# A change to a kernel

A Trainium2 kernel in raw Bass. Each change is traced through the code before it is run; then its result is given, and at the end why.

## The inputs

From the reference program:

~~~python
D_MODEL = 1024
BATCH = 1
SEQ = 512
DEPTH = 1
N_MEM = 256
RMS_EPS = 1e-6
GN_EPS = 1e-5
ATT_HEADS = 8
ATT_HEAD_DIM = 64
ATT_WIDTH = ATT_HEADS * ATT_HEAD_DIM
ROT_DIM = ATT_HEAD_DIM // 4
ROPE_THETA = 500000.0
DILATED_PATTERNS = ((128, 1), (512, 4), (2048, 16))
RET_HEADS = 4
RET_HEAD_DIM = 128
RET_WIDTH = RET_HEADS * RET_HEAD_DIM
RET_CHUNK = 128
RET_ROPE_THETA = 10000.0
MIX_WIDTH = ATT_WIDTH + RET_WIDTH
IN_PROJ_WIDTH = 3 * ATT_WIDTH + 4 * RET_WIDTH
XATT_HEADS = 4
XATT_HEAD_DIM = D_MODEL // XATT_HEADS
FFN_HIDDEN = -(-(8 * D_MODEL) // (3 * 256)) * 256
GRID_W = 64
CTX_LEN = 256
EPS = 1e-6
N_MOD = 6
GDN_HEADS = 8
GDN_DK = 128
GDN_DV = 128
GDN_CONV = 5
GDN_CHUNK = 64
DT_MIN = 0.001
DT_MAX = 0.1
GDN_QKV_W = GDN_HEADS * (2 * GDN_DK + GDN_DV)
MLA_HEADS = 8
MLA_Q_LORA = 384
MLA_KV_LORA = 256
MLA_NOPE = 128
MLA_ROPE = 64
MLA_V = 128
MLA_QK = MLA_NOPE + MLA_ROPE
Q_BLOCK = 128
ROPE_THETA_2 = 10000.0
ROPE_AXIS = MLA_ROPE // 2
D_FF = 4 * D_MODEL
def setup_inputs(seed=0):
    out = dict(first_inputs(seed))
    for name, value in second_inputs(seed + 1).items():
        if name != "x":
            out[name + "_2"] = value
    return out
def setup_inputs(seed=0):
    import zlib
    import numpy as np
    out = dict(_drawn_inputs(seed))
    spreads = {}
    factors = {'ret_gn_g': 2.725,
     'ctx_2': 5.697,
     'b_mod_2': 7.742,
     'norm_attn_2': 8.0,
     'norm_mlp_2': 8.0,
     'gdn_out_norm_2': 8.0,
     'mla_q_a_norm_2': 8.0,
     'mla_kv_a_norm_2': 8.0,
     'w_uq_2': 2.993,
     'q_norm_2': 8.0,
     'k_norm_2': 8.0}
    for name, (base, spread) in spreads.items():
        noise = np.random.default_rng([zlib.crc32(name.encode()), seed]).standard_normal(out[name].shape)
        drawn = base * np.exp(spread * noise) if base else spread * noise
        out[name] = jnp.asarray(drawn.astype(out[name].dtype))
    for name, factor in factors.items():
        out[name] = (out[name] * factor).astype(out[name].dtype)
    return out
~~~

## The kernel

This version passes the check below. Parts that the changes do not touch are left out, as marked.

~~~python
import numpy as np
import concourse.bass as bass
from concourse import mybir
from contextlib import ExitStack
F32 = mybir.dt.float32
F32R = mybir.dt.float32r
ALU = mybir.AluOpType
ACT = mybir.ActivationFunctionType
AX = mybir.AxisListType
MU, AD, SU, MAX = ALU.mult, ALU.add, ALU.subtract, ALU.max
NT = 512
NC = 256
NA = NT + NC
KT = 8
NEG = -1e30
K = 256
SBW = 206 * K
SMALL = {}
def _small_layout():
    at = 0
# ... lines 21 to 27 stand in the diff
NSMALL = _small_layout()
# ... lines 29 to 35 stand in the diff
        out[name] = at
        at += n
    return out
FAMILY = {**{tag: "norm" for tag in ("mix", "mem", "pm", "pf", "ctx", "pa", "pl")},
          **{tag: "end" for tag in ("p1", "p2", "p3")}, **{tag: "rot" for tag in ("qk", "rk", "lq", "lk")},
          **{tag: "split" for tag in ("o", "y", "y1", "y2", "m", "hx", "ml", "f", "f2", "act")},
          **{tag: "soft" for tag in ("x", "s")}}
# ... lines 43 to 49 stand in the diff
    def __init__(self):
        self.count, self.value, self.sems, self.live = {}, {}, {}, False
# ... lines 52 to 55 left out
    def named(self, name):
        part, _, what = name.rpartition("_")
# ... lines 58 to 60 left out
    def at(self, name, *key):
        if not self.live:
            return None, 0
        return self.sems[self.named(name)], self.value[(name,) + key]
    def up(self, name, *key, by=1):
        sem = self.named(name)
        n = self.count[sem] = self.count.get(sem, 0) + by
        if not self.live:
            assert (name,) + key not in self.value, (name, key)
            self.value[(name,) + key] = n
            return None, by
        assert self.value[(name,) + key] == n, (name, key)
        return self.sems[sem], by
    def land(self, name, *key):
        return self.up(name, *key, by=16)
class Quiet:
    def then_inc(self, sem, n):
        return self
QUIET = Quiet()
SETS = {ACT.Exp: "natural_log_exp_and_others", ACT.Ln: "natural_log_exp_and_others", ACT.Silu: "silu_and_others",
        ACT.Sigmoid: "sigmoid_and_others"}
class Engine:
    def __init__(self, e):
        self.e, self.seen, self.set = e, {}, None
    def wait_ge(self, sem, n):
        if self.e is not None and self.seen.get(sem.name, 0) < n:
            self.seen[sem.name] = n
            self.e.wait_ge(sem, n)
    def matmul(self, o, l, r, start, stop):
        return QUIET if self.e is None else self.e.matmul(o, l, r, start=start, stop=stop)
    def transpose(self, o, i, ident):
        return QUIET if self.e is None else self.e.transpose(o, i, ident)
    def act(self, o, i, f, scale=1.0, bias=0.0, acc=None):
        if self.e is None:
            return QUIET
        if f in SETS and self.set != SETS[f]:
            self.set = SETS[f]
            self.e.preload_act_table_set(self.set)
        if acc is None:
            return self.e.activation(o, i, f, bias=bias, scale=scale)
# ... lines 101 to 106 stand in the diff
        return QUIET if self.e is None else self.e.tensor_tensor(o, a, b, op)
    def ts(self, o, a, s1, op0, s2=None, op1=None):
        if self.e is None:
            return QUIET
        return self.e.tensor_scalar(o, a, s1, None, op0) if op1 is None else self.e.tensor_scalar(o, a, s1, s2, op0, op1)
    def stt(self, o, a, s, b, op0, op1):
        return QUIET if self.e is None else self.e.scalar_tensor_tensor(o, a, s, b, op0, op1)
# ... lines 114 to 119 left out
        return QUIET if self.e is None else self.e.tensor_reduce(o, i, AX.X, op, negate=negate)
# ... lines 121 to 126 left out
    def dma(self, o, i):
        return QUIET if self.e is None else self.e.dma_start(o, i)
def weave(*parts):
    parts = list(parts)
    while parts:
        for g in list(parts):
            if any(g is x for x in parts):
                try:
                    next(g)
                except StopIteration:
                    parts = [x for x in parts if x is not g]
def whole(g):
    for _ in g:
        pass
def program(nc, D, out):
    tally = Tally()
    at, up, land = tally.at, tally.up, tally.land
    with ExitStack() as ctx:
        with nc.sbuf_tensor("sb", [128, SBW], F32) as t:
            sb0 = t[:, 0:1]
        rounded = {}
        for o in [*range(0, 64 * K, 1024), *range(64 * K, SBW, 512)]:
            n = 1024 if o < 64 * K else 512
            with ExitStack() as st:
                if o:
                    st.enter_context(nc.sbuf_tensor(f"below{o}", [128, o], F32))
                rounded[o] = st.enter_context(nc.sbuf_tensor(f"r{o}", [128, n], F32R))[:, 0:1], n
# ... lines 154 to 156 left out
        def S(o, *dims, p=0, n=128):
            return bass.AP(sb0.tensor, p * SBW + o, [[SBW, n]] + dims_of(dims))
        def R(o, *dims, p=0, n=128):
            o0 = o - o % (1024 if o < 64 * K else 512)
            t, width = rounded[o0]
            return bass.AP(t.tensor, p * width + o - o0, [[width, n]] + dims_of(dims))
        def P(o, *dims, p=0, n=128):
            return bass.AP(ps0.tensor, p * 4096 + o, [[4096, n]] + dims_of(dims))
        SLOT = [i * 4 * K for i in range(6)]
        HI = [24 * K, 28 * K]
        XT, HT = 32 * K, 48 * K
        c = 64 * K
        CO = placed(C0, c)
# ... lines 170 to 172 left out
        EPS6, EPS5, NEGA = c, c + 1, c + 2
# ... lines 174 to 177 left out
        W = 68 * K
        assert c + 64 <= W
        IDN, ONES = S(CO["ident"], 128), S(CO["ones"], 128)
        def sm(name, k=0, p=0, n=128):
            return S(SM + SMALL[name] + k, 1, p=p, n=n)
        chunks, CI, slot_of, turn = [], {}, {}, [0, 0]
        def chunk(key, src, cols, two=False, after=()):
            i = len(chunks)
            if two:
                raw, lo = turn[1] % 3, 3 + turn[1] % 2
                turn[1] += 1
            else:
                raw = lo = turn[0] % 6
                turn[0] += 1
            chunks.append(dict(src=src, cols=cols, raw=SLOT[raw], lo=SLOT[lo], hi=HI[i % 2], slot=raw,
                               raw_after=slot_of.get(raw), lo_after=slot_of.get(lo), after=after))
            slot_of[raw] = slot_of[lo] = i
            CI.setdefault(key, []).append(i)
# ... lines 196 to 214 left out
        for k0 in (0, 11):
# ... lines 216 to 220 left out
        for h in range(8):
            for i in range(3):
# ... lines 223 to 229 stand in the diff
        for mt in range(8):
            columns("w_gate", [mt])
# ... lines 232 to 235 left out
        for k0 in (0, 16):
# ... lines 237 to 268 left out
        BK = {}
        free = {b: [] for b in range(8)}
# ... lines 271 to 274 left out
        def project(e, cs, kts, pieces, every=0, M=128):
            k0 = 0
            for c in cs:
                w, kn = chunks[c], min(8, kts - k0)
# ... lines 279 to 317 left out
        def sums_pe(e, tag, bank, n=NT, kts=KT):
# ... lines 319 to 327 left out
        def squares_act(e, tag, src, events, n=NT, kts=KT):
# ... lines 329 to 334 left out
        def root_act(e, tag, dst, n=NT, dim=1024, last=KT - 1, events=()):
# ... lines 336 to 343 left out
        def scaled_dve(e, tag, gain, row, lo, before=()):
# ... lines 345 to 373 left out
        RET = [("w_rq", rqT, i) for i in range(4)] + [("w_rk", rkT, i) for i in range(4)]
# ... lines 375 to 418 left out
        def rotate_dve(e, tag, i, bank, o, tmp, tables, n=NT, parts=128, before=()):
            cos, sin = tables
            e.wait_ge(*at(tag + "_pm", i))
            for x in before:
                e.wait_ge(*at(*x))
            e.tt(S(tmp, n, n=parts), P(bank * 512, n, n=parts), S(sin, n, n=parts), MU).then_inc(*up(tag + "_t", i))
            e.tt(S(o, n, n=parts), S(o, n, n=parts), S(cos, n, n=parts), MU).then_inc(*up(tag + "_c", i))
            e.wait_ge(*at(tag + "_c", i))
            e.tt(S(o, n, n=parts), S(o, n, n=parts), S(tmp, n, n=parts), AD).then_inc(*up(tag + "_rot", i))
# ... lines 428 to 439 left out
            def take():
                ring[0] += 1
                return (ring[0] - 1) % 2
# ... lines 443 to 508 left out
        ST = [T0 + 5120 + i * 64 for i in range(4)]
# ... lines 510 to 519 left out
            def take():
                ring[0] += 1
                return 4 + (ring[0] - 1) % 2
# ... lines 523 to 662 left out
            def take():
                ring[0] += 1
                return (ring[0] - 1) % 4
# ... lines 666 to 742 left out
            def turned(nb):
                e.wait_ge(*at("r_t", nb))
                for j in range(4):
                    e.wait_ge(*at("rg_ev", j))
                    e.stt(S(yT + (4 + j) * NT + nb * 128, 128), P(BK["r_t", nb] * 512 + j * 128, 128), sm("ret_gn_g", j),
                          S(rgT + j * NT + nb * 128, 128), MU, MU).then_inc(*up("r_y", nb, j))
# ... lines 749 to 829 left out
        def end_dve(e, got, tag, keys, Z, row, gain, added=None, filler=None):
# ... lines 831 to 883 left out
        XST = [T0 + 3072 + i * 4 for i in range(8)]
# ... lines 885 to 1052 left out
            def take():
                ring[0] += 1
                return (ring[0] - 1) % 4
# ... lines 1056 to 1127 left out
        hcT = W + 5 * K
# ... lines 1129 to 1172 left out
        def fence(e, events):
            for x in events:
                e.wait_ge(*at(*x))
# ... lines 1176 to 1179 left out
        HX = cols_of(XT, HT, NT)
        def HC(k):
            return S(hcT + k * NC, NC)
        BGT = W2
        GC, GT, EG, KD, GL, NEG_EG, TD = (BGT + 288 + i * 96 for i in range(7))
        W3 = W2 + 5 * K
        tA, tB, BG = W3, W3 + NA, W3 + 2 * NA
        OS = W3
# ... lines 1188 to 1193 left out
        HEADS = [tuple(c + i * 2816 + j for j in (0, 512, 1280, 2048)) for i in range(3)]
        DX = c + 3 * 2816
        c = DX + 512
        BATCH = [(0, 4), (4, 2)]
        NTY = []
        for _, n in BATCH:
            NTY.append(tuple(c + j * n * 128 for j in range(5)))
            c += n * 640
        UU, QKD, QDD, STA, SMR = ([[None] * 2 for _ in range(2)] for _ in range(5))
# ... lines 1203 to 1704 left out
        gdn_end = [("c_o", 7, 0, 5), ("c_o", 7, 1, 5), ("c_v", 7, 1, 5), ("od_a", 7, 1), ("od_a", 7, 2), ("od_d", 7, 0),
                   ("od_d", 7, 3), ("c_kd", 7, 1, 4)]
        def gdn_step(step, gates, proj, post, chain, batch):
            parts = []
# ... lines 1709 to 1722 left out
            def take():
                count[0] += 1
                return 3 + (count[0] - 1) % 5
# ... lines 1726 to 1746 left out
        cqT = y2 + 4096
        ckT = cqT + 3 * NT
# ... lines 1749 to 1765 stand in the diff
        chunks[first_merge + 5]["after"] = [("l_uq", 7), ("l_uk", 7)]
        def z_turns():
            for mt in range(8):
                yield "z", mt, 0
                yield "z", mt, 1
            for blk in range(4):
                for g in range(2):
                    yield "norm", blk, g
                    yield "turn", blk, g
# ... lines 1775 to 1788 left out
        def z_act(e, got):
            for what, i, g in z_turns():
# ... lines 1791 to 1794 left out
                elif what == "norm":
# ... lines 1796 to 1798 left out
                    e.act(S(ST8 + 16, 4), S(ST8 + 8, 4), ACT.Exp, scale=-0.5).then_inc(*up("z_rs", i, g))
                yield
        def z_dve(e, got):
            for what, i, g in z_turns():
                og = OS + i * 1024 + g * 512
                if what == "z" and g == 0:
                    lo_to(e, got, min(CI["w_z", i][0] + 1, last_two))
                elif what == "norm":
                    e.wait_ge(*at("z_sq", i, g))
                    e.reduce(S(ST8, 4), S(ZSQ, (128, 4), 128), AD).then_inc(*up("z_red", i, g))
                    e.wait_ge(*at("z_rs", i, g))
                    e.tt(S(og, (128, 4), 128), S(og, (128, 4), 128), S(ST8 + 16, (1, 4), (0, 128)), MU).then_inc(*up("z_on", i, g))
                elif what == "turn":
                    dst = S(y1 + 4 * g * NT + i * 128, (512, 4), 128)
                    e.wait_ge(*at("z_tr", i, g))
# ... lines 1814 to 1836 stand in the diff
                whole(project(e, CI["w_cq", mt], KT, [(b, NT, *HX, hx)]))
                free[b], BK["cq", mt] = [("cq_ev", mt)], b
            b = take()
            for k in range(3):
                fence(e, [("l_sq", k)] + (free[b] if k == 0 else []))
                e.matmul(P(b * 512, NT), ONES, S(SQM[k % 2], NT), k == 0, k == 2).then_inc(*up("l_sum", k))
            free[b], BK["cq_sum"] = [("cq_ln",)], b
# ... lines 1844 to 1850 stand in the diff
                for k in range(2):
                    j = 3 + 2 * i + k
                    fence(e, [("l_sq", j)] + (free[b] if k == 0 else []))
                    e.matmul(P(b * 512, n), ONES, S(SQM[j % 2], n), k == 0, k == 1).then_inc(*up("l_sum", j))
                free[b], BK["ck_sum", i] = [("ck_ln", i)], b
        def rank_act(e, got):
            for mt in range(3):
                hi_to(e, got, CI["w_cq", mt][0] + 1)
# ... lines 1859 to 1865 stand in the diff
            e.act(S(RL, NT), S(RL, NT), ACT.Exp, scale=-0.5).then_inc(*up("cq_rs"))
            for mt in range(3):
# ... lines 1868 to 1886 stand in the diff
            for k in range(3):
# ... lines 1888 to 1928 stand in the diff
            for k in range(2):
                e.wait_ge(*at("ck_n", k))
                e.matmul(P(b1 * 512, NT), S(WUK + k * 128, 128), S(ckT + k * NA, NT), k == 0, k == 1)
            fence(e, free[b2])
# ... lines 1933 to 1948 stand in the diff
                b = take()
                fence(e, [("uv", h)] + free[b])
                for j in range(nb):
                    for k in range(2):
                        m = e.matmul(P(b * 512 + j * 128, 128), S(ckT + k * NA + (b0 + j) * 128, 128), S(WUV + k * 128, 128),
                                     k == 0, k == 1)
# ... lines 1955 to 1991 stand in the diff
                e.wait_ge(*at("l_uv", h, g))
                if h >= 2:
# ... lines 1994 to 2039 stand in the diff
                    fence(e, [("pt_a", h, 3), ("pt_d", h, 3), ("v_ev", h, 1)] + free[b])
                    for j in range(6):
                        m = e.matmul(P(b * 512, NT), S(vh + j * 128, 128), S(PTM + j * 512, 512), j == 0, j == 5)
                    m.then_inc(*up("l_o", h))
                    free[b] = [("y2_ev", h)]
                    yield
                    continue
                new, old = turn_
# ... lines 2048 to 2057 stand in the diff
                    u = 4 * h + old
                    for g, (b0, nb) in enumerate(((0, 4), (4, 2))):
# ... lines 2060 to 2066 left out
        def latent_dve(e, h):
            for turn_ in attend_turns2():
                new, old = turn_ if turn_ != "values" else (None, None)
                if new is not None:
                    u = 4 * h + new
                    st = STM[u % 6]
# ... lines 2073 to 2078 stand in the diff
                    e.ts(S(SCM[u % 3], NA), S(SCM[u % 3], NA), S(st + 2, 1), MU).then_inc(*up("s_v", u))
                if old is not None:
                    u = 4 * h + old
                    e.wait_ge(*at("s_t", u, 0))
                    if h:
                        e.wait_ge(*at("l_o", h - 1))
                    e.copy(S(PTM + old * 128, (512, 4), 128),
                           P((6 + (9 * h + 2 * old) % 2) * 512, (128, 4), 128)).then_inc(*up("pt_d", h, old))
                yield
        def latent_act(e, h):
            for turn_ in attend_turns2():
                new, old = turn_ if turn_ != "values" else (None, None)
                if turn_ == "values":
                    e.wait_ge(*at("l_o", h))
                    e.act(S(y2 + h * NT, NT), P((6 + (9 * h + 8) % 2) * 512, NT), ACT.Copy).then_inc(*up("y2_ev", h))
# ... lines 2094 to 2104 stand in the diff
                    if h:
                        e.wait_ge(*at("l_o", h - 1))
                    e.act(S(PTM + 2048 + old * 128, (512, 2), 128), P((6 + (9 * h + 2 * old + 1) % 2) * 512, (128, 2), 128),
                          ACT.Copy).then_inc(*up("pt_a", h, old))
                yield
        def some(g, n):
            for _ in range(n):
                try:
                    next(g)
                except StopIteration:
                    return
                yield
        def latent_step(step, attend, front, zg):
            weave(*(([attend(step - 1)] if step else []) + ([front(step)] if step < 8 else []) + [some(zg, 4)]))
        def latent_sp(e, got):
            fence(e, gdn_end)
# ... lines 2121 to 2130 stand in the diff
            count = [0]
            def take():
                count[0] += 1
                return (count[0] - 1) % 2
            rank_pe(e, take)
            zg = z_pe(e, take)
            for step in range(9):
# ... lines 2138 to 2144 stand in the diff
            for step in range(9):
                if step == 8:
# ... lines 2147 to 2149 left out
        def latent_dve_all(e, got):
            fence(e, gdn_end)
            rank_dve(e, got)
            zg = z_dve(e, got)
            for step in range(9):
                if step == 8:
                    lo_to(e, got, first_merge + 1)
                latent_step(step, lambda h: latent_dve(e, h), lambda h: front_dve(e, h), zg)
# ... lines 2158 to 2170 stand in the diff
            return ("x_mid", k)
        def merge_sp(e, got):
            for mt in range(8):
                for key in (("w_gate", mt), ("w_gate", 8 + mt), ("w_bg", mt), ("w_bm", mt)):
                    load_to(e, got, CI[key][0] + 5)
                    if mt == 7 and key == ("w_gate", 15):
                        for k in range(KT):
                            e.wait_ge(*at("w_used", CI["w_gate", 15][0]))
                            e.wait_ge(*at(f"x{k}", "saved"))
                            e.dma(S(XT + k * NT, NT), out[:, k * NT:(k + 1) * NT]).then_inc(*land(f"x{k}", "back"))
# ... lines 2181 to 2184 left out
            def take():
                count[0] += 1
                return (count[0] - 1) % 8
# ... lines 2188 to 2395 left out
        def _(e):
            tensor(Engine(e))
        @block.vector
        def _(e):
            vector(Engine(e))
        @block.scalar
        def _(e):
            scalar(Engine(e))
        @block.gpsimd
        def _(e):
            gpsimd(Engine(e))
        @block.sync
        def _(e):
            sync(Engine(e))
def _tables():
# ... lines 2411 to 2441 left out
    lev = [(a // (2 << lv) == b // (2 << lv)) & (a >> lv != b >> lv) for lv in range(7)]
    inv = (f(10000.0) ** (-np.arange(16, dtype=f) / f(16))).astype(f)
# ... lines 2444 to 2450 stand in the diff
        b0 = 32 * g
# ... lines 2452 to 2462 stand in the diff
    import concourse.bacc as _bacc
    from concourse import mybir as _mybir
# ... lines 2465 to 2467 left out
    A = {}
    def cont(a):
        return _np.ascontiguousarray(a)
    def wT(w, M=128):
        k, m = w.shape
        return cont(w.reshape(k // 128, 128, m // M, M).transpose(2, 1, 0, 3).reshape(m // M, 128, (k // 128) * M))
# ... lines 2474 to 2490 left out
    parts = []
    for n in (3072, 1024, 16, 16, 384, 256, 64, 2048):
        parts.append(w[:, o:o + n])
# ... lines 2494 to 2501 stand in the diff
    A["w_mlp1"], A["w_mlp2"] = wT(g["w_mlp_in_2"]), wT(g["w_mlp_out_2"])
    small = _np.zeros((128, NSMALL), _np.float32)
# ... lines 2504 to 2513 left out
    put("gdn_out", colz(g["gdn_out_norm_2"]))
    put("q_a", colz(g["mla_q_a_norm_2"]))
# ... lines 2516 to 2522 stand in the diff
    put("alog", g["gdn_a_log_2"].reshape(16, 1), 32)
    A["small"] = small
    A["c0"], A["c1"], A["c2"], A["c3"] = _tables()
    nc = _bacc.Bacc("TRN2", target_bir_lowering=False, num_devices=1)
    D, arrays = {}, {}
    for name, a in A.items():
        arrays["in_" + name] = a
        D[name] = nc.dram_tensor("in_" + name, a.shape, _mybir.dt.from_np(a.dtype), kind="ExternalInput").ap()
# ... lines 2531 to 2535 left out
~~~

## The check

Each version is built for the chip and then run in the instruction-level simulator with its race detector on. The run must end, and the outputs must be finite and agree with the reference within bounds. A version can fail by a data race, a semaphore race, a deadlock, NaN or inf, wrong values, a read of memory that it has not written, or a refusal by the build. The simulator fills memory that was never written with NaN and refuses most reads of bytes that still belong to an earlier tile. The race detector takes semaphore waits and drains, with what follows from them, as order. Queue order serves between TensorE's matmuls and transposes, except in the row-tile case below; on another engine it does not order a compute instruction's write after an earlier compute instruction's read, whatever the distance. It also counts as data races, when nothing orders them, two engines on one PSUM bank and 32-partition quadrant, reads included; two matmuls from different row tiles of one tiling mode into one bank and quadrant; and two Pool instructions in which different Q7 cores both read or both write the same 16 partitions, the cores being counted from each operand's start partition. A wait on an engine's compute instruction covers its earlier compute instructions. Most reads of SBUF or PSUM bytes last written under another tensor's name are refused, padding included.

## Change 1, to the kernel above

~~~diff
--- before.py
+++ after.py
@@ -21,7 +21,7 @@
     for name, n in (("pre_mix_g", 8), ("post_mix_g", 8), ("pre_mem_g", 8), ("post_mem_g", 8), ("mem_norm_g", 8),
                     ("pre_ffn_g", 8), ("post_ffn_g", 8), ("attn_gn_g", 4), ("ret_gn_g", 4), ("b_mod", 48),
                     ("norm_attn", 8), ("norm_mlp", 8), ("gdn_out", 1), ("q_a", 3), ("kv_a", 2), ("q_norm", 2),
-                    ("k_norm", 2), ("cc", 16), ("conv", 120), ("dt", 1), ("alog", 1)):
+                    ("k_norm", 2), ("swap", 2), ("half", 2), ("cc", 16), ("conv", 120), ("dt", 1), ("alog", 1)):
         SMALL[name] = at
         at += n
     return at
@@ -29,7 +29,8 @@
 C0 = {"ident": 128, "ones": 128, "pre": 128, "suf": 128}
 C1 = {"maskA": 512, "cosA": 512, "sinA": 512, "cosR": 512, "sinR": 512, "decay": 2048, "permA": 128, "permR": 128}
 C2 = {"negF": 128, "negB": 128, "lev": 896}
-C3 = {"cosM": 512, "sinM": 512, "permM": 64}
+C3 = {"cosM": 512, "sinM": 512}
+SWAP = [(i + 16) % 32 for i in range(32)]
 def placed(sizes, at):
     out = {}
     for name, n in sizes.items():
@@ -43,7 +44,7 @@
 KINDS = {"ev": "evicted", "ln": "root_ln", "rs": "root_rs", "sq": "squares", "sum": "sums", "tr": "turned"}
 DEEDS = {"a_sq": "pool_sq", "z_sq": "pool_sq", "a_ct": "turned", "r_t": "turned", "b_t0": "turned", "row": "turned",
          **{x: "gates_by_dve" for x in ("g_bgt", "g_c", "g_n", "g_ng", "g_td", "g_y", "g_z")},
-         **{x: "gates_by_act" for x in ("g_l", "g_e", "g_ne", "g_sig")}, "eps5": "eps", "eps6": "eps",
+         **{x: "gates_by_act" for x in ("g_l", "g_e", "g_ne", "g_sig")}, "eps5": "eps", "eps6": "eps", "eps_q": "eps", "l_add": "pool_add", "l_uqn": "l_uq",
          "uq": "m0", "uk": "m1", "uv": "m2", "c1_in": "table_in", "c2_in": "table_in", "c3_in": "table_in",
          "mem_in": "rows_in", "ctx_in": "rows_in"}
 class Tally:
@@ -101,6 +102,8 @@
         return self.e.activation(o, i, f, bias=bias, scale=scale, accum_out=acc)
     def copy(self, o, i):
         return QUIET if self.e is None else self.e.tensor_copy(o, i)
+    def shuffle(self, o, i, lanes):
+        return QUIET if self.e is None else self.e.stream_shuffle(o, i, lanes)
     def memset(self, o, v):
         return QUIET if self.e is None else self.e.memset(o, v)
     def tt(self, o, a, b, op):
@@ -223,7 +226,7 @@
                 chunk(("w_qkv", i * 8 + h), D["w_qkv"][i * 8 + h][:, 0:1024], 1024, True)
         columns("w_cq", range(3), two=True)
         columns("w_ckv", range(2), two=True)
-        chunk(("w_kr", 0), D["w_kr"][0][:, 0:512], 512, True)
+        chunk(("w_kr", 0), D["w_kr"][0][:, 0:1024], 1024, True)
         columns("w_z", range(8), two=True)
         turn[0] = 0
         last_two = len(chunks) - 1
@@ -1749,17 +1752,22 @@
         krT = ckT + 2 * NA
         O3 = placed(C3, krT + NA)
         c = krT + NA + sum(C3.values())
-        WUQ, WUK, WUV = SLOT[5], SLOT[5] + 576, BGT + 544
-        assert BGT + 800 <= W3
+        WUQ, WUK, WUV = SLOT[5], SLOT[5] + 768, BGT + 544
+        RQ = [BGT + 800 + i * 8 for i in range(2)]
+        EPSQ = BGT + 816
+        assert BGT + 820 <= W3
         ZSQ, ST8 = BGT, BGT + 512
         SQM = [c + i * 512 for i in range(2)]
         RL, TL = W, W + 768
+        KR2, SQR = hcT, hcT + 768
         c += 1024
-        QH = [c + i * 1024 for i in range(2)]
+        QH = [c + i * 512 for i in range(2)]
+        QR = [c + 1024 + i * 512 for i in range(2)]
         KH = [c + 2048 + i * 1536 for i in range(2)]
         VH = [c + 5120 + i * 768 for i in range(2)]
         SCM = [c + 6656 + i * 768 for i in range(3)]
         PTM = c + 8960
+        COSK, SINK = PTM, PTM + 512
         STM = [c + 12032 + i * 4 for i in range(6)]
         assert c + 12056 <= SBW
         TOK = [(0, NT), (NT, NC)]
@@ -1814,23 +1822,21 @@
                     e.wait_ge(*at("z_ev", 7))
                     e.stt(dst, P(BK["z_tr", i, g] * 512, (128, 4), 128), sm("gdn_out"), dst, MU, MU).then_inc(*up("z_y", i, g))
                 yield
-        def z_pool(e):
-            for blk in range(4):
-                for g in range(2):
-                    if blk or g:
-                        e.wait_ge(*at("z_red", blk - 1 + g, 1 - g))
-                    og = OS + blk * 1024 + g * 512
-                    e.tt(S(ZSQ, 512), S(og, 512), S(og, 512), MU).then_inc(*up("z_sq", blk, g))
-        sums = [0]
-        def part_squares(e, tag, key, parts, n0, n, events):
-            for j, (o, np_) in enumerate(parts):
-                i = sums[0]
-                sums[0] += 1
-                for x in events:
-                    e.wait_ge(*at(*x))
-                if i >= 2:
-                    e.wait_ge(*at("l_sum", i - 2))
-                e.act(S(SQM[i % 2], n, n=np_), S(o + n0, n, n=np_), ACT.Square).then_inc(*up("l_sq", i))
+        def z_pool(e, before):
+            for what, i, g in z_turns():
+                if what == "norm":
+                    if i or g:
+                        e.wait_ge(*at("z_red", i - 1 + g, 1 - g))
+                    og = OS + i * 1024 + g * 512
+                    e.wait_ge(*at(*before[0]))
+                    e.tt(S(ZSQ, 512), S(og, 512), S(og, 512), MU).then_inc(*up("z_sq", i, g))
+                    before[0] = ("z_sq", i, g)
+                yield
+        def square_of(e, i, o, n, events, bank=None):
+            fence(e, events)
+            if i >= 2:
+                e.wait_ge(*at("l_sum", i - 2))
+            e.act(S(SQM[i % 2], n), S(o, n) if bank is None else P(bank * 512, n), ACT.Square).then_inc(*up("l_sq", i))
         def rank_pe(e, take):
             for mt in range(3):
                 b = take()
@@ -1844,7 +1850,7 @@
             for mt in range(3):
                 b1, b2 = take(), take()
                 key = ("w_ckv", mt) if mt < 2 else ("w_kr", 0)
-                whole(project(e, CI[key], KT, [(b1, NT, *HX, hx), (b2, NC, HC, None, hc)], M=128 if mt < 2 else 64))
+                whole(project(e, CI[key], KT, [(b1, NT, *HX, hx), (b2, NC, HC, None, hc)]))
                 free[b1], free[b2], BK["ck", mt] = [("ck_ev", mt, 0)], [("ck_ev", mt, 1)], (b1, b2)
             for i, (n0, n) in enumerate(TOK):
                 b = take()
@@ -1859,7 +1865,7 @@
                 e.wait_ge(*at("w_used", CI["w_cq", mt][0]))
                 e.act(S(cqT + mt * NT, NT), P(BK["cq", mt] * 512, NT), ACT.Copy).then_inc(*up("cq_ev", mt))
             for k in range(3):
-                part_squares(e, "cq", k, [(cqT + k * NT, 128)], 0, NT, [("cq_ev", k)])
+                square_of(e, k, cqT + k * NT, NT, [("cq_ev", k)])
             e.wait_ge(*at("l_sum", 2))
             e.act(S(RL, NT), P(BK["cq_sum"] * 512, NT), ACT.Ln, scale=1.0 / 384, bias=S(EPS6, 1)).then_inc(*up("cq_ln"))
             e.wait_ge(*at("cq_ln"))
@@ -1868,19 +1874,22 @@
                 c = CI["w_ckv", mt][0] if mt < 2 else CI["w_kr", 0][0]
                 hi_to(e, got, c + 1)
                 e.wait_ge(*at("w_used", c))
-                dst, M = (ckT + mt * NA, 128) if mt < 2 else (krT, 64)
+                dst = ckT + mt * NA if mt < 2 else krT
                 for i, (n0, n) in enumerate(TOK):
-                    e.act(S(dst + n0, n, n=M), P(BK["ck", mt][i] * 512, n, n=M), ACT.Copy).then_inc(*up("ck_ev", mt, i))
+                    e.act(S(dst + n0, n), P(BK["ck", mt][i] * 512, n), ACT.Copy).then_inc(*up("ck_ev", mt, i))
             for i, (n0, n) in enumerate(TOK):
                 for k in range(2):
-                    part_squares(e, "ck", (i, k), [(ckT + k * NA, 128)], n0, n, [("ck_ev", k, 1)])
+                    square_of(e, 3 + 2 * i + k, ckT + k * NA + n0, n, [("ck_ev", k, 1)])
                 e.wait_ge(*at("l_sum", 4 + 2 * i))
                 e.wait_ge(*at("cq_n", 2))
                 e.act(S(RL + n0, n), P(BK["ck_sum", i] * 512, n), ACT.Ln, scale=1.0 / 256,
                       bias=S(EPS6, 1)).then_inc(*up("ck_ln", i))
                 e.wait_ge(*at("ck_ln", i))
                 e.act(S(RL + n0, n), S(RL + n0, n), ACT.Exp, scale=-0.5).then_inc(*up("ck_rs", i))
+            e.wait_ge(*at("ck_ev", 2, 1))
+            e.act(S(KR2, NA), S(krT, NA), ACT.Square).then_inc(*up("kr_sq"))
         def rank_dve(e, got):
+            e.memset(S(EPSQ, 1), 192e-6).then_inc(*up("eps_q"))
             for mt in range(3):
                 lo_to(e, got, CI["w_cq", mt][0] + 1)
             e.wait_ge(*at("cq_rs"))
@@ -1888,41 +1897,49 @@
                 e.stt(S(cqT + k * NT, NT), S(cqT + k * NT, NT), sm("q_a", k), S(RL, NT), MU, MU).then_inc(*up("cq_n", k))
             for mt in range(3):
                 lo_to(e, got, (CI["w_ckv", mt][0] if mt < 2 else CI["w_kr", 0][0]) + 1)
+            e.wait_ge(*at("c3_in"))
+            for i, (o, src, gain) in enumerate(((COSK, "cosM", sm("k_norm", 1)), (SINK, "sinM", sm("swap", 1)),
+                                                (O3["cosM"], "cosM", sm("q_norm", 1)), (O3["sinM"], "sinM", sm("swap", 0)))):
+                e.ts(S(o, NT), S(O3[src], NT), gain, MU).then_inc(*up("l_tab", i))
             e.wait_ge(*at("ck_rs", 1))
             for k in range(2):
                 e.stt(S(ckT + k * NA, NA), S(ckT + k * NA, NA), sm("kv_a", k), S(RL, NA), MU, MU).then_inc(*up("ck_n", k))
-        def front_turns():
-            return ["q", "qsq", "wait", "qsum", "qn", "qrot", "ksq0", "wait", "ksum0", "wait", "ksum1", "kn", "v0", "v1"]
+            e.wait_ge(*at("kr_sq"))
+            e.wait_ge(*at("l_tab", 3))
+            e.shuffle(S(TL, NT), S(krT, NT), SWAP).then_inc(*up("kr_t", 0))
+            e.wait_ge(*at("kr_t", 0))
+            e.tt(S(TL, NT), S(TL, NT), S(SINK, NT), MU).then_inc(*up("kr_t", 1))
+            e.tt(S(krT, NT), S(krT, NT), S(COSK, NT), MU).then_inc(*up("kr_t", 2))
+            e.ts(S(krT + NT, NC), S(krT + NT, NC), sm("k_norm", 1), MU).then_inc(*up("kr_t", 3))
+            e.wait_ge(*at("kr_t", 2))
+            e.tt(S(krT, NT), S(krT, NT), S(TL, NT), AD).then_inc(*up("kr_t", 4))
         def front_pe(e, h, take):
-            qh, kh, vh = QH[h % 2], KH[h % 2], VH[h % 2]
-            base = 7 + 6 * h
-            def sum_of(tag, i0, n, parts):
-                b = take()
-                for j, np_ in enumerate(parts):
-                    fence(e, [("l_sq", i0 + j)] + (free[b] if j == 0 else []))
-                    e.matmul(P(b * 512, n), S(CO["ones"], 128, n=np_), S(SQM[(i0 + j) % 2], n, n=np_), j == 0,
-                             j == len(parts) - 1).then_inc(*up("l_sum", i0 + j))
-                free[b], BK[tag, h] = [(tag + "_ln", h)], b
-            def turned(tag, o, ready):
-                b = take()
-                fence(e, [ready, ("c3_in",)] + free[b])
-                e.matmul(P(b * 512, NT, n=64), S(O3["permM"], 64, n=64), S(o, NT, n=64), True, True).then_inc(*up(tag + "_pm", h))
-                free[b], BK[tag + "_pm", h] = [(tag + "_t", h)], b
-            b1, b2 = take(), take()
+            kh, vh = KH[h % 2], VH[h % 2]
+            width = 128 if h % 2 else 256
+            i0 = 7 + 3 * h
+            b1 = take()
             fence(e, [("uq", h)] + free[b1])
             for k in range(3):
                 e.wait_ge(*at("cq_n", k))
-                e.matmul(P(b1 * 512, NT), S(WUQ + k * 192, 128), S(cqT + k * NT, NT), k == 0, k == 2)
-            fence(e, free[b2])
-            for k in range(3):
-                m = e.matmul(P(b2 * 512, NT, n=64), S(WUQ + k * 192 + 128, 64), S(cqT + k * NT, NT), k == 0, k == 2)
+                m = e.matmul(P(b1 * 512, NT), S(WUQ + k * width, 128), S(cqT + k * NT, NT), k == 0, k == 2)
+            free[b1], BK["q", h] = [("l_sq", i0)], b1
+            if h % 2 == 0:
+                m.then_inc(*up("l_uqn", h))
+                b2 = take()
+                fence(e, free[b2])
+                for k in range(3):
+                    m = e.matmul(P(b2 * 512, NT), S(WUQ + k * width + 128, 128), S(cqT + k * NT, NT), k == 0, k == 2)
+                free[b2], BK["qr", h] = [("qr_sq", h)], b2
             m.then_inc(*up("l_uq", h))
-            free[b1], free[b2], BK["q_ev", h] = [("q_ev", h, 0)], [("q_ev", h, 1)], (b1, b2)
-            yield
-            yield
-            yield
-            sum_of("q", base, NT, (128, 64))
-            yield
+            yield
+            yield
+            yield
+            b = take()
+            fence(e, [("l_add", i0)] + free[b])
+            for j in range(4):
+                m = e.matmul(P(b * 512 + j, 1), S(SQM[i0 % 2] + j * 128, 128), S(CO["ones"], 1), True, True)
+            m.then_inc(*up("l_sum", i0))
+            free[b], BK["q_sum", h] = [("q_ln", h)], b
             yield
             b1, b2 = take(), take()
             fence(e, [("uk", h)] + free[b1])
@@ -1933,16 +1950,15 @@
             for k in range(2):
                 m = e.matmul(P(b2 * 512, NC), S(WUK + k * 128, 128), S(ckT + k * NA + NT, NC), k == 0, k == 1)
             m.then_inc(*up("l_uk", h))
-            free[b1], free[b2], BK["k_ev", h] = [("k_ev", h, 0)], [("k_ev", h, 1)], (b1, b2)
-            yield
-            turned("lq", qh + NT, ("q_n", h, 1))
-            yield
-            yield
-            yield
-            sum_of("k0", base + 2, NT, (128, 64))
-            yield
-            yield
-            sum_of("k1", base + 4, NC, (128, 64))
+            free[b1], free[b2], BK["k", h] = [("l_sq", i0 + 1)], [("l_sq", i0 + 2)], (b1, b2)
+            yield
+            yield
+            yield
+            for g, (n0, n) in enumerate(TOK):
+                b = take()
+                fence(e, [("l_add", i0 + 1 + g)] + free[b])
+                e.matmul(P(b * 512, n), ONES, S(SQM[(i0 + 1 + g) % 2], n), True, True).then_inc(*up("l_sum", i0 + 1 + g))
+                free[b], BK["k_sum", h, g] = [("k_ln", h, g)], b
             yield
             yield
             for g, (b0, nb) in enumerate(((0, 4), (4, 2))):
@@ -1955,37 +1971,44 @@
                 m.then_inc(*up("l_uv", h, g))
                 free[b], BK["v_ev", h, g] = [("v_ev", h, g)], b
                 yield
-            turned("lk", kh + NA, ("k_n", h, 1))
-            yield
         def front_act(e, h):
             qh, kh, vh = QH[h % 2], KH[h % 2], VH[h % 2]
-            b1, b2 = BK["q_ev", h]
-            e.wait_ge(*at("l_uq", h))
+            i0 = 7 + 3 * h
+            e.wait_ge(*(at("l_uq", h) if h % 2 else at("l_uqn", h)))
             if h >= 2:
                 e.wait_ge(*at("s_s", h - 2, 3))
-            e.act(S(qh, NT), P(b1 * 512, NT), ACT.Copy).then_inc(*up("q_ev", h, 0))
-            e.act(S(qh + NT, NT, n=64), P(b2 * 512, NT, n=64), ACT.Copy).then_inc(*up("q_ev", h, 1))
-            yield
-            part_squares(e, "q", h, [(qh, 128), (qh + NT, 64)], 0, NT, [("q_ev", h, 1)])
-            yield
-            yield
-            root_part(e, "q", h, 8 + 6 * h, 0, NT, [("k_n", h - 1, 1)] if h else [("ck_n", 1)])
-            yield
-            yield
-            b1, b2 = BK["k_ev", h]
+            e.act(S(qh, NT), P(BK["q", h] * 512, NT), ACT.Copy, scale=sm("q_norm", 0)).then_inc(*up("q_ev", h))
+            square_of(e, i0, 0, NT, [], BK["q", h])
+            if h % 2 == 0:
+                e.wait_ge(*at("lq_c", h))
+                if h:
+                    e.wait_ge(*at("l_add", i0 - 3))
+                e.act(S(SQR, NT), P(BK["qr", h] * 512, NT), ACT.Square).then_inc(*up("qr_sq", h))
+            yield
+            yield
+            yield
+            e.wait_ge(*at("l_sum", i0))
+            e.wait_ge(*at("eps_q"))
+            if h >= 2:
+                e.wait_ge(*at("s_e", 4 * (h - 2) + 3))
+            e.act(S(RQ[h % 2] + 4, 4), P(BK["q_sum", h] * 512, 4), ACT.Ln, bias=S(EPSQ, 1)).then_inc(*up("q_ln", h))
+            e.wait_ge(*at("q_ln", h))
+            e.act(S(RQ[h % 2], 4), S(RQ[h % 2] + 4, 4), ACT.Exp, scale=-0.5).then_inc(*up("q_rs", h))
+            yield
             e.wait_ge(*at("l_uk", h))
-            e.act(S(kh, NT), P(b1 * 512, NT), ACT.Copy).then_inc(*up("k_ev", h, 0))
-            e.act(S(kh + NT, NC), P(b2 * 512, NC), ACT.Copy).then_inc(*up("k_ev", h, 1))
-            yield
-            yield
-            part_squares(e, "k", h, [(kh, 128), (krT, 64)], 0, NT, [("k_ev", h, 1), ("ck_ev", 2, 1)])
-            yield
-            yield
-            root_part(e, "k0", h, 10 + 6 * h, 0, NT, [("q_n", h, 1)])
-            part_squares(e, "k", h, [(kh, 128), (krT, 64)], NT, NC, [])
-            yield
-            yield
-            root_part(e, "k1", h, 12 + 6 * h, NT, NC, [])
+            for g, (n0, n) in enumerate(TOK):
+                e.act(S(kh + n0, n), P(BK["k", h][g] * 512, n), ACT.Copy, scale=sm("k_norm", 0)).then_inc(*up("k_ev", h, g))
+                square_of(e, i0 + 1 + g, 0, n, [], BK["k", h][g])
+            yield
+            yield
+            yield
+            for g, (n0, n) in enumerate(TOK):
+                e.wait_ge(*at("l_sum", i0 + 1 + g))
+                e.wait_ge(*(at("k_n", h - 1, 1) if h else at("ck_n", 1)))
+                e.act(S(RL + n0, n), P(BK["k_sum", h, g] * 512, n), ACT.Ln, scale=1.0 / 192,
+                      bias=S(EPS6, 1)).then_inc(*up("k_ln", h, g))
+                e.wait_ge(*at("k_ln", h, g))
+                e.act(S(RL + n0, n), S(RL + n0, n), ACT.Exp, scale=-0.5).then_inc(*up("k_rs", h, g))
             yield
             yield
             for g, (b0, nb) in enumerate(((0, 4), (4, 2))):
@@ -1994,46 +2017,56 @@
                     e.wait_ge(*at("l_o", h - 2))
                 e.act(S(vh + b0 * 128, nb * 128), P(BK["v_ev", h, g] * 512, nb * 128), ACT.Copy).then_inc(*up("v_ev", h, g))
                 yield
-            yield
-        def root_part(e, tag, h, last, n0, n, events):
-            e.wait_ge(*at("l_sum", last))
-            fence(e, events)
-            e.act(S(RL + n0, n), P(BK[tag, h] * 512, n), ACT.Ln, scale=1.0 / 192, bias=S(EPS6, 1)).then_inc(*up(tag + "_ln", h))
-            e.wait_ge(*at(tag + "_ln", h))
-            e.act(S(RL + n0, n), S(RL + n0, n), ACT.Exp, scale=-0.5).then_inc(*up(tag + "_rs", h))
         def front_dve(e, h):
-            qh, kh = QH[h % 2], KH[h % 2]
+            kh = KH[h % 2]
+            if h % 2 == 0:
+                o = QR[h // 2 % 2]
+                raw = P(BK["qr", h] * 512, NT)
+                e.wait_ge(*at("l_uq", h))
+                e.wait_ge(*(at("lq_rot", h - 2) if h else at("kr_t", 4)))
+                e.shuffle(S(TL, NT), raw, SWAP).then_inc(*up("lq_sh", h))
+                if h >= 4:
+                    e.wait_ge(*at("s_s", h - 3, 3))
+                e.tt(S(o, NT), raw, S(O3["cosM"], NT), MU).then_inc(*up("lq_c", h))
+                e.wait_ge(*at("lq_sh", h))
+                e.tt(S(TL, NT), S(TL, NT), S(O3["sinM"], NT), MU).then_inc(*up("lq_t", h))
+                e.wait_ge(*at("lq_t", h))
+                e.tt(S(o, NT), S(o, NT), S(TL, NT), AD).then_inc(*up("lq_rot", h))
+            for _ in range(8):
+                yield
+            e.wait_ge(*at("k_rs", h, 1))
+            e.wait_ge(*at("kr_t", 4))
+            e.tt(S(kh, NA), S(kh, NA), S(RL, NA), MU).then_inc(*up("k_n", h, 0))
+            if h >= 2:
+                e.wait_ge(*at("s_s", h - 2, 3))
+            e.stt(S(kh + NA, NA), S(krT, NA), sm("half", h % 2), S(RL, NA), MU, MU).then_inc(*up("k_n", h, 1))
+            yield
+            yield
+            yield
+        def front_pool(e, h, before):
+            i0, p = 7 + 3 * h, 64 * (h % 2)
+            yield
+            e.wait_ge(*at("l_sq", i0))
+            e.wait_ge(*at("qr_sq", h - h % 2))
+            q = S(SQM[i0 % 2], NT, p=p, n=64)
+            e.wait_ge(*at(*before[0]))
+            e.tt(q, q, S(SQR, NT, p=p, n=64), AD).then_inc(*up("l_add", i0))
+            before[0] = ("l_add", i0)
             for _ in range(4):
                 yield
-            e.wait_ge(*at("q_rs", h))
-            e.ts(S(RL, NT), S(RL, NT), 192.0 ** -0.5, MU).then_inc(*up("q_sc", h))
-            e.wait_ge(*at("q_sc", h))
-            e.stt(S(qh, NT), S(qh, NT), sm("q_norm", 0), S(RL, NT), MU, MU).then_inc(*up("q_n", h, 0))
-            e.stt(S(qh + NT, NT, n=64), S(qh + NT, NT, n=64), sm("q_norm", 1, n=64), S(RL, NT, n=64), MU,
-                  MU).then_inc(*up("q_n", h, 1))
-            yield
-            yield
-            e.wait_ge(*at("c3_in"))
-            rotate_dve(e, "lq", h, BK["lq_pm", h], qh + NT, TL, (O3["cosM"], O3["sinM"]), parts=64,
-                       before=[("lk_rot", h - 1)] if h else gdn_end)
-            yield
-            for _ in range(5):
-                yield
-            e.wait_ge(*at("k1_rs", h))
-            e.stt(S(kh, NA), S(kh, NA), sm("k_norm", 0), S(RL, NA), MU, MU).then_inc(*up("k_n", h, 0))
-            e.stt(S(kh + NA, NA, n=64), S(krT, NA, n=64), sm("k_norm", 1, n=64), S(RL, NA, n=64), MU,
-                  MU).then_inc(*up("k_n", h, 1))
-            yield
-            yield
-            yield
-            rotate_dve(e, "lk", h, BK["lk_pm", h], kh + NA, TL, (O3["cosM"], O3["sinM"]), parts=64,
-                       before=[("lq_rot", h)])
+            for g, (n0, n) in enumerate(TOK):
+                k = S(SQM[(i0 + 1 + g) % 2], n, n=64)
+                e.wait_ge(*at("l_sq", i0 + 1 + g))
+                e.wait_ge(*at("kr_sq"))
+                e.wait_ge(*at(*before[0]))
+                e.tt(k, k, S(KR2 + n0, n, n=64), AD).then_inc(*up("l_add", i0 + 1 + g))
+                before[0] = ("l_add", i0 + 1 + g)
             yield
         def attend_turns2():
             return [(0, None), (1, None), (None, 0), (2, None), (None, 1), (3, None), (None, 2), (None, None), (None, 3),
                     (None, None), (None, None), "values"]
         def latent_pe(e, h):
-            qh, kh, vh = QH[h % 2], KH[h % 2], VH[h % 2]
+            qh, qr, kh, vh = QH[h % 2], QR[h // 2 % 2], KH[h % 2], VH[h % 2]
             for turn_ in attend_turns2():
                 if turn_ == "values":
                     b = 6 + (9 * h + 8) % 2
@@ -2048,10 +2081,10 @@
                 if new is not None:
                     u = 4 * h + new
                     b = 2 + 2 * (u % 2)
-                    fence(e, [("lq_rot", h), ("lk_rot", h)] + free[b] + free[b + 1])
+                    fence(e, [("lq_rot", h - h % 2), ("q_ev", h), ("k_n", h, 1)] + free[b] + free[b + 1])
                     for n0, n in TOK:
                         e.matmul(P(b * 512 + n0, n), S(qh + new * 128, 128), S(kh + n0, n), True, False)
-                        m = e.matmul(P(b * 512 + n0, n), S(qh + NT + new * 128, 128, n=64), S(kh + NA + n0, n, n=64), False, True)
+                        m = e.matmul(P(b * 512 + n0, n), S(qr + new * 128, 128), S(kh + NA + n0, n), False, True)
                     m.then_inc(*up("s_s", h, new))
                     free[b] = free[b + 1] = [("s_e", u)]
                 if old is not None:
@@ -2073,6 +2106,9 @@
                     b = 2 + 2 * (u % 2)
                     e.wait_ge(*at("s_s", h, new))
                     e.reduce(S(st, 1), P(b * 512, NA), MAX, negate=True).then_inc(*up("s_m", u))
+                    e.wait_ge(*at("s_m", u))
+                    e.wait_ge(*at("q_rs", h))
+                    e.ts(S(st + 3, 1), S(st, 1), S(RQ[h % 2] + new, 1), MU).then_inc(*up("s_b", u))
                     e.wait_ge(*at("s_e", u))
                     e.reciprocal(S(st + 2, 1), S(st + 1, 1)).then_inc(*up("s_r", u))
                     e.wait_ge(*at("s_r", u))
@@ -2094,11 +2130,11 @@
                 if new is not None:
                     u = 4 * h + new
                     st = STM[u % 6]
-                    e.wait_ge(*at("s_m", u))
+                    e.wait_ge(*at("s_b", u))
                     if u >= 3:
                         e.wait_ge(*at("s_t", u - 3, 1))
-                    e.act(S(SCM[u % 3], NA), P((2 + 2 * (u % 2)) * 512, NA), ACT.Exp, bias=S(st, 1),
-                          acc=S(st + 1, 1)).then_inc(*up("s_e", u))
+                    e.act(S(SCM[u % 3], NA), P((2 + 2 * (u % 2)) * 512, NA), ACT.Exp, scale=S(RQ[h % 2] + new, 1),
+                          bias=S(st + 3, 1), acc=S(st + 1, 1)).then_inc(*up("s_e", u))
                 if old is not None:
                     u = 4 * h + old
                     e.wait_ge(*at("s_t", u, 1))
@@ -2121,10 +2157,16 @@
             e.dma(S(O3["cosM"], sum(C3.values())), D["c3"]).then_inc(*land("c3_in"))
             load_to(e, got, CI["w_z", 1][0])
             for h in range(8):
-                for name, key, dst, n in (("uq", "l_uq", WUQ, 576), ("uk", "l_uk", WUK, 256), ("uv", "l_uv", WUV, 256)):
-                    if h:
-                        e.wait_ge(*(at(key, h - 1, 1) if name == "uv" else at(key, h - 1)))
-                    e.dma(S(dst, n), D["w_" + name][h]).then_inc(*land(name, h))
+                uq = D["w_uq"][h // 2][:, 768:1152] if h % 2 else D["w_uq"][h // 2][:, 0:768]
+                if h:
+                    e.wait_ge(*at("l_uq", h - 1))
+                e.dma(S(WUQ, 384 if h % 2 else 768), uq).then_inc(*land("uq", h))
+                if h:
+                    e.wait_ge(*at("l_uk", h - 1))
+                e.dma(S(WUK, 256), D["w_uk"][h]).then_inc(*land("uk", h))
+                if h:
+                    e.wait_ge(*at("l_uv", h - 1, 1))
+                e.dma(S(WUV, 256), D["w_uv"][h]).then_inc(*land("uv", h))
                 load_to(e, got, min(CI["w_z", 0][0] + 2 * h + 3, last_two))
             load_to(e, got, first_merge + 4)
         def latent_pe_all(e):
@@ -2138,7 +2180,6 @@
                 latent_step(step, lambda h: latent_pe(e, h), lambda h: front_pe(e, h, take), zg)
             whole(zg)
         def latent_act_all(e, got):
-            sums[0] = 0
             fence(e, gdn_end)
             rank_act(e, got)
             zg = z_act(e, got)
@@ -2158,13 +2199,17 @@
             whole(zg)
         def latent_pool(e):
             fence(e, gdn_end)
-            z_pool(e)
+            before = [("c_kd", 7, 1, 4)]
+            zg = z_pool(e, before)
+            for h in range(8):
+                weave(front_pool(e, h, before), some(zg, 4))
+            whole(zg)
         mL = OS
         y1H, y2H, mH = (y2 + 4096 + i * 4096 for i in range(3))
         GA = [W + i * 512 for i in range(6)]
         SQ["mm"] = [W + 3072, W + 3584]
         assert W + 4096 <= OS and mH + 4096 <= SBW
-        latent_end = [("y2_ev", 7), ("z_y", 3, 1), ("l_o", 7), ("lk_rot", 7), ("pt_d", 7, 3), ("pt_a", 7, 3)]
+        latent_end = [("y2_ev", 7), ("z_y", 3, 1), ("l_o", 7), ("k_n", 7, 1), ("pt_d", 7, 3), ("pt_a", 7, 3)]
         def branches_of(mt):
             return [(("w_bg", mt), y1H, y1, "y1"), (("w_bm", mt), y2H, y2, "y2")]
         def added(k):
@@ -2444,7 +2489,6 @@
     row = np.repeat(np.arange(8, dtype=f), 64)
     colp = np.tile(np.arange(64, dtype=f), 8)
     cM, sM = np.zeros((128, 512)), np.zeros((128, 512))
-    pM = np.zeros((128, 64))
     for g, ps in enumerate((row, colp)):
         ang = (ps[:, None] * inv).astype(f)
         cs, sn = np.cos(ang).T, np.sin(ang).T
@@ -2452,11 +2496,9 @@
         cM[b0:b0 + 16] = cM[b0 + 16:b0 + 32] = cs
         sM[b0:b0 + 16] = -sn
         sM[b0 + 16:b0 + 32] = sn
-        for i in range(16):
-            pM[b0 + 16 + i, b0 + i] = 1
-            pM[b0 + i, b0 + 16 + i] = 1
+    cM[64:], sM[64:] = cM[:64], sM[:64]
     c2 = [np.where(b >= a, 0.0, NEG), np.where(b <= a, 0.0, NEG), *lev]
-    c3 = [cM, sM, pM]
+    c3 = [cM, sM]
     return [np.concatenate([np.asarray(x, dtype=f) for x in cs_], axis=1) for cs_ in (c0, c1, c2, c3)]
 def kernel(**inputs):
     import numpy as _np
@@ -2494,8 +2536,10 @@
         o += n
     A["w_qkv"], A["w_z"] = wT(parts[0]), wT(parts[1])
     A["w_bd"] = wT(_np.concatenate([parts[2], _np.zeros((1024, 16), _np.float32), parts[3]], axis=1), 48)
-    A["w_cq"], A["w_ckv"], A["w_kr"], A["w_gate"] = wT(parts[4]), wT(parts[5]), wT(parts[6], 64), wT(parts[7])
-    A["w_uq"] = wT(g["w_uq_2"], 192)
+    A["w_cq"], A["w_ckv"], A["w_kr"], A["w_gate"] = wT(parts[4]), wT(parts[5]), wT(_np.concatenate([parts[6]] * 2, axis=1)), wT(parts[7])
+    uq = g["w_uq_2"].reshape(3, 128, 4, 2, 192).transpose(2, 1, 0, 3, 4)
+    first = _np.concatenate([uq[:, :, :, 0, :128], uq[:, :, :, 0, 128:], uq[:, :, :, 1, 128:]], axis=3)
+    A["w_uq"] = cont(_np.concatenate([first.reshape(4, 128, 768), uq[:, :, :, 1, :128].reshape(4, 128, 384)], axis=2))
     ukv = g["w_ukv_2"].reshape(256, 8, 256)
     A["w_uk"], A["w_uv"] = wT(ukv[:, :, :128].reshape(256, 1024)), wT(ukv[:, :, 128:].reshape(256, 1024))
     A["w_bg"], A["w_bm"], A["w_out2"] = wT(g["w_branch_gdn_2"]), wT(g["w_branch_mla_2"]), wT(g["w_out_2"])
@@ -2516,7 +2560,9 @@
     put("kv_a", colz(g["mla_kv_a_norm_2"]))
     for n, v in (("q_norm", g["q_norm_2"]), ("k_norm", g["k_norm_2"])):
         put(n, v[:128, None])
-        small[:64, SMALL[n] + 1] = v[128:]
+        small[:64, SMALL[n] + 1] = small[64:, SMALL[n] + 1] = v[128:]
+        small[:, SMALL["swap"] + (n == "k_norm")] = _np.tile(v[128:].reshape(2, 2, 16)[:, ::-1].reshape(64), 2)
+    small[:64, SMALL["half"]] = small[64:, SMALL["half"] + 1] = 1.0
     put("cc", _np.stack([colz(g["c_2"]), colz(g["c_ctx_2"])], axis=2).reshape(128, 16))
     put("conv", g["conv_qkv_2"].reshape(5, 24, 128).transpose(2, 1, 0).reshape(128, 120))
     put("dt", g["gdn_dt_bias_2"].reshape(16, 1), 32)
~~~

### Trace

**Step 1. The diff in order.**
- Small layout: adds `swap` (2) and `half` (2).
- `C3` drops `permM`; `SWAP` swaps the 16-lane halves of 32.
- `DEEDS`: `eps_q` joins `eps`, `l_add` becomes `pool_add`, `l_uqn` joins `l_uq`.
- `Engine.shuffle` is added. `w_kr` widens to 1024 columns.
- Layout: `WUK` at `SLOT[5] + 768`; new `RQ`, `EPSQ`, `KR2`, `SQR`, `QR`; `COSK`/`SINK` alias `PTM`; `QH` slots are 512.
- `z_pool` becomes a generator with a `before` chain; `square_of` replaces `part_squares`.
- Rank stage: 128-row `krT`, `kr_sq`, the `EPSQ` memset, four `l_tab` scalings, `kr_t` 0 to 4.
- Fronts: q sums as four N=1 matmuls into one bank, squares straight from PSUM, Pool adds `l_add`, rope by shuffle for head pairs.
- Attention: `s_b` on DVE; Exp with per-query scale and bias; the second score matmul reads 128 rows of `QR`.
- DMA of `uq` in pairs; `latent_pool` weaves; `latent_end` uses `k_n`.
- Host: duplicated tables, `w_kr`, `w_uq` repacked, gains for `swap` and `half`.

**Step 2. Space and layout.** `WUQ` takes 768 and `WUK` 256, which is 1024 = 4*K, exactly slot 5. The two-part chunks use raw slots 0 to 2 and lo slots 3 and 4, so slot 5 is free of them. `WUV` ends at BGT+800, `RQ` at 816, `EPSQ` at 817, inside the asserted 820. `QH` ends at c+1024, `QR` at c+2048, where `KH` begins. `KR2` (768) and `SQR` (512) take 1280 of `hcT`'s 2048 words. `kr_sq` writes there after `ck_ev 2,1`, which follows the last matmul on `hc`. No overlap is found.

**Step 3. Arithmetic of the new norm.** `q_ln` takes ln(sum + 192e-6) and the Exp at -0.5 gives 1/sqrt(sum + 192 eps), which is rsqrt(mean + eps) times 192^-0.5, so the removed `q_sc` factor is kept. Scores have queries on partitions, since `qh` is the stationary operand; N=1 matmuls with `SQM` chunks as stationary put query j*128+p at partition p, column j, which matches `RQ + new`. `st` holds the negated maximum, so `st + 3` is the right bias. The half mask zeroes the other head's 64 rows in `kh + NA`. The `swap` gain reverses the 16-blocks, as the shuffle does. Values agree.

**Step 4. N=1 matmuls, each starting.** Each has start and stop true on its own column of one bank. The PSUM page of the Trainium skill says the start clears bits, not data; nothing accumulates here, so the earlier columns survive.

**Step 5. Rank tables.** The new lines are `e.wait_ge(*at("c3_in"))`, then a loop of `e.ts(S(o, NT), S(O3[src], NT), gain, MU).then_inc(*up("l_tab", i))`. By hand:
- i=0 reads `O3["cosM"]`, writes `COSK`.
- i=1 reads `O3["sinM"]`, writes `SINK`.
- i=2 reads `O3["cosM"]`, writes `O3["cosM"]`.
- i=3 reads `O3["sinM"]`, writes `O3["sinM"]`.

Question: what orders the write of i=2 after the read of i=0? Both are VectorE instructions reading the same 512 words. There is no wait inside the loop; the only wait before it is `c3_in`, which precedes i=0. The first wait on any `l_tab` is `e.wait_ge(*at("l_tab", 3))`, after all four. The check states that off TensorE queue order does not order a write after an earlier read, whatever the distance. So i=2 against i=0 on `cosM`, and i=3 against i=1 on `sinM`, are unordered accesses. The increments exist, but nothing consumes them in time. No other engine's event falls between them that could carry the order, as the loop issues the four back to back. This is a data race, on every schedule.

**Step 6. The `kr_t` chain beside it.** `kr_t 0` reads `krT`, and the wait on it precedes `kr_t 2`, which writes `krT`. The final add waits `kr_t 2`, which covers 1. `kr_sq`, the ACT reader of `krT`, is waited first. Later readers wait `kr_t 4`, covering 3. This chain closes, which makes the missing wait of step 5 stand out.

**Step 7. `QR`, `TL`, PSUM sharing.** For h=0 the shuffle waits `kr_t 4`; for h=2 it waits `lq_rot 0` before rewriting `TL`. At h=4 `QR[0]` is rewritten after `s_s(1,3)`, the last reader. The `qr` bank is read by DVE (shuffle, `lq_c`), and ACT squares it only after `at("lq_c", h)`; the bank is freed by `qr_sq`, which follows both. The shuffle has one PSUM source and `lq_c` one PSUM input. The q and k banks are read by ACT alone and freed by `l_sq`, issued after the copy.

**Step 8. Pool adds.** For odd h the query add's operands start at partition 64, so cores counted from the start differ from those of full-width `z_sq`. Each Pool instruction waits `before[0]`, the previous one, so they are chained. `SQM` indices: h=0 gives i0=7, using slots 1, 0, 1; the square of 9 waits `l_sum 7`. h=7 gives 56 to 58. `SQR` is rewritten after `l_add` of i0-3, the odd head's add. Closed.

**Step 9. Progress.** In step h, round 0, Pool's `z_sq` needs the prior `z_red`; round 1's `l_add` needs `l_sq` and `qr_sq` from ACT round 0, which needs `lq_c` from DVE round 0; PE's sum sits at round 3. K products come at round 4, adds at 5, sums at 7, `k_n` at 8. No cycle appears. `z_turns` has 32 turns, and Pool takes 4 in each of 8 steps.

**Step 10. `RQ`, `STM`, `RL`, `PTM`.** `RQ` is rewritten after `s_e(4(h-2)+3)`, which follows the `s_b` reads. `st + 3` is rewritten after DVE's wait on `s_e(u-6)`. `RL` waits `k_n h-1,1`. `pt_d` overwrites `COSK` only after DVE has waited `kr_t 4`. All close.

**Step 11. Forecast.** The one fault found is the unordered read-then-overwrite of the `cosM` and `sinM` tables in the `l_tab` loop. Values would probably come out right, so the race detector is what should report it, before any comparison of outputs. A data race is the expected first failure.

Verdict before the run: it fails with a data race (chance of passing: 7 in 100).

### Result

The version passed the check. It also gave the right result on a Trainium2 chip.

## Why change 1 passed

A near version failed with a data race:

~~~text
RaceCondition: Serialization hazard (Pool instruction with Q7 core 4 reading SBUF partitions 64-79 then Pool instruction with Q7 core 0 reading SBUF partitions 64-79): the earlier instruction is Pool instruction #197 and engine Pool is only synchronized with Pool instructions through #196 when the current instruction issues; two Q7 cores both reading, or both writing, the same 16 SBUF partitions at the same time can corrupt data and hang the Pool engine (seen on trn2 hardware). Make the Pool engine wait for the earlier instruction's completion before it issues the current one.
Earlier instruction:
[cut]
~~~

From that version to this one:

~~~diff
--- before.py
+++ after.py
@@ -1823,5 +1823,5 @@
                     e.stt(dst, P(BK["z_tr", i, g] * 512, (128, 4), 128), sm("gdn_out"), dst, MU, MU).then_inc(*up("z_y", i, g))
                 yield
-        def z_pool(e):
+        def z_pool(e, before):
             for what, i, g in z_turns():
                 if what == "norm":
@@ -1829,5 +1829,7 @@
                         e.wait_ge(*at("z_red", i - 1 + g, 1 - g))
                     og = OS + i * 1024 + g * 512
+                    e.wait_ge(*at(*before[0]))
                     e.tt(S(ZSQ, 512), S(og, 512), S(og, 512), MU).then_inc(*up("z_sq", i, g))
+                    before[0] = ("z_sq", i, g)
                 yield
         def square_of(e, i, o, n, events, bank=None):
@@ -2042,5 +2044,5 @@
             yield
             yield
-        def front_pool(e, h):
+        def front_pool(e, h, before):
             i0, p = 7 + 3 * h, 64 * (h % 2)
             yield
@@ -2048,5 +2050,7 @@
             e.wait_ge(*at("qr_sq", h - h % 2))
             q = S(SQM[i0 % 2], NT, p=p, n=64)
+            e.wait_ge(*at(*before[0]))
             e.tt(q, q, S(SQR, NT, p=p, n=64), AD).then_inc(*up("l_add", i0))
+            before[0] = ("l_add", i0)
             for _ in range(4):
                 yield
@@ -2055,5 +2059,7 @@
                 e.wait_ge(*at("l_sq", i0 + 1 + g))
                 e.wait_ge(*at("kr_sq"))
+                e.wait_ge(*at(*before[0]))
                 e.tt(k, k, S(KR2 + n0, n, n=64), AD).then_inc(*up("l_add", i0 + 1 + g))
+                before[0] = ("l_add", i0 + 1 + g)
             yield
         def attend_turns2():
@@ -2194,7 +2200,8 @@
         def latent_pool(e):
             fence(e, gdn_end)
-            zg = z_pool(e)
+            before = [("c_kd", 7, 1, 4)]
+            zg = z_pool(e, before)
             for h in range(8):
-                weave(front_pool(e, h), some(zg, 4))
+                weave(front_pool(e, h, before), some(zg, 4))
             whole(zg)
         mL = OS
~~~

The place closest to failure is the Pool queue, which now holds instructions with two start partitions. `z_sq` covers 128 partitions from start 0. The query add of an odd head uses `p=64 * (h % 2)` and `n=64`. Pool cores count from the operand's start, so partitions 64-79 belong to core 4 in `z_sq` and to core 0 in that add.

By the weave, steps 0 to 3 spend Pool's sixteen `z` turns, and step 4 starts the norms. At h=5, round 0 issues `z_sq` (1,0) and round 1 issues `l_add` 22. The add's other waits, `l_sq` and `qr_sq`, do not follow that `z_sq`. The line that orders them is `e.wait_ge(*at(*before[0]))`, with `before[0]` reset after every Pool instruction.

The near version lacks exactly these lines. Its message names core 4 then core 0, both reading 64-79, with Pool synchronized only through #196 when #197 is the earlier one. The likely pair is that `z_sq` and `l_add` 22, since the message does not name them. The rule comes from the message and the check text; the GPSIMD page agrees that consecutive Pool instructions are no barrier.

The trace in hindsight. Step 5 went wrong. It declared a certain race between i=0 reading `O3["cosM"]` and i=2 rewriting it, with i=3 against i=1 on `sinM`. It applied the check's sentence on queue order and write-after-read to VectorE. The run reported nothing there and the chip gave the right result. The printed loop indeed has no wait between these instructions, so what clears the pair is not shown. The VectorE page measures stale data for read-after-write only, and puts a pipeline flush after each operation. Step 6's remark about a missing wait falls with step 5, and so do step 11's forecast of a data race and the verdict.

Step 8 closed the real risk correctly but did not say where it bites. Its count "h=7 gives 56 to 58" is wrong: `i0 = 7 + 3 * h` gives 28, so head 7 uses 28 to 30; the slot argument does not depend on it. Step 9's `z_sq` in "step h" exists only from step 4, since sixteen `z` turns come first. No second fault was named.

To carry over. When a change gives Pool instructions different start partitions, recount the cores from each start and find the wait on the previous Pool instruction for every neighbouring pair in the weave.
